# A change to a kernel

A Trainium2 kernel in raw Bass. Each change is traced through the code before it is run; then its result is given, and at the end why.

## The inputs

From the reference program:

~~~python
D_MODEL = 1024
BATCH = 1
SEQ = 1024
DEPTH = 1
DEC_BATCH = 8
DEC_SEQ = 4
PAST_LEN = 8192
PAGE_SIZE = 128
EPS = 1e-6
R_WIDTH = D_MODEL
R_HEAD = 64
R_HEADS = R_WIDTH // R_HEAD
R_DECAY_LORA = 64
R_AAA_LORA = 64
R_GATE_LORA = 128
R_COLS = 3 * R_WIDTH + R_DECAY_LORA + R_AAA_LORA + R_GATE_LORA
R_LN_EPS = 64e-5
S5_WIDTH = D_MODEL
S5_GROUP = 16
S5_GROUPS = S5_WIDTH // S5_GROUP
S5_STATE = 64
M_WIDTH = 2 * D_MODEL
M_HEAD = 64
M_HEADS = M_WIDTH // M_HEAD
M_GROUPS = 4
M_HPG = M_HEADS // M_GROUPS
M_STATE = 128
M_CONV = 4
M_CONV_DIM = M_WIDTH + 2 * M_GROUPS * M_STATE
SSD_CHUNK = 128
MEM_LEN = 256
XA_HEADS = 4
XA_HEAD_DIM = D_MODEL // XA_HEADS
D_FF = 4 * D_MODEL
N_BRANCH = 3
IN_SIZES = (N_BRANCH * D_MODEL, R_COLS, S5_WIDTH, M_WIDTH, M_CONV_DIM, M_HEADS)
IN_COLS = sum(IN_SIZES)
kernel_name = 'hybrid_rwkv7_s5_ssd_memxattn_step'
~~~

The reference program's inputs, by name, type and shape:

~~~text
x_prompt: float32 [1, 1024, 1024]
x_sample: float32 [8, 4, 1024]
cache_mem_k: float32 [1, 8, 256, 4, 256]
cache_mem_v: float32 [1, 8, 256, 4, 256]
state_rwkv: float32 [1, 8, 16, 64, 64]
state_rwkv_shift: float32 [1, 8, 3328]
state_s5_re: float32 [1, 8, 64, 64]
state_s5_im: float32 [1, 8, 64, 64]
state_conv: float32 [1, 8, 3, 3072]
state_ssm: float32 [1, 8, 32, 64, 128]
mem_prompt: float32 [1, 256, 1024]
norm_mix_pre: float32 [1, 1024]
norm_mix_post: float32 [1, 1024]
norm_xa_pre: float32 [1, 1024]
norm_xa_post: float32 [1, 1024]
norm_mlp_pre: float32 [1, 1024]
norm_mlp_post: float32 [1, 1024]
norm_mem: float32 [1, 1024]
w_in: float32 [1, 1024, 12576]
w_out: float32 [1, 1024, 1024]
rwkv_mu: float32 [1, 3328]
rwkv_w0: float32 [1, 1024]
rwkv_w2: float32 [1, 64, 1024]
rwkv_a0: float32 [1, 1024]
rwkv_a2: float32 [1, 64, 1024]
rwkv_g2: float32 [1, 128, 1024]
rwkv_k_k: float32 [1, 1024]
rwkv_k_a: float32 [1, 1024]
rwkv_r_k: float32 [1, 16, 64]
rwkv_ln_w: float32 [1, 1024]
rwkv_ln_b: float32 [1, 1024]
w_out_rwkv: float32 [1, 1024, 1024]
s5_a_re: float32 [1, 64, 64]
s5_a_im: float32 [1, 64, 64]
s5_log_dt: float32 [1, 64]
s5_b_re: float32 [1, 64, 64, 16]
s5_b_im: float32 [1, 64, 64, 16]
s5_c_re: float32 [1, 64, 16, 64]
s5_c_im: float32 [1, 64, 16, 64]
s5_d: float32 [1, 1024]
s5_w_glu: float32 [1, 1024, 1024]
w_out_s5: float32 [1, 1024, 1024]
m_conv_w: float32 [1, 4, 3072]
m_conv_b: float32 [1, 3072]
m_dt_bias: float32 [1, 32]
m_a_log: float32 [1, 32]
m_d: float32 [1, 32]
m_norm: float32 [1, 2048]
w_out_mamba: float32 [1, 2048, 1024]
xa_wq: float32 [1, 1024, 1024]
xa_wk: float32 [1, 1024, 1024]
xa_wv: float32 [1, 1024, 1024]
xa_wo: float32 [1, 1024, 1024]
mlp_w1: float32 [1, 1024, 4096]
mlp_w2: float32 [1, 4096, 1024]
~~~

## The kernel

This version passes the check below. Parts that the changes do not touch are left out, as marked.

~~~python
from contextlib import ExitStack
import concourse.bass as bass
from concourse import mybir
F32 = mybir.dt.float32
F32R = mybir.dt.float32r
I32 = mybir.dt.int32
ACT = mybir.ActivationFunctionType
ALU = mybir.AluOpType
AX = mybir.AxisListType
P = 128
D = 1024
KD = D // P
# ... lines 13 to 51 left out
    def __init__(self, k, ctx, name, tiles=KD):
# ... lines 53 to 98 left out
    while any(t is not None for t in due):
# ... lines 100 to 110 left out
        S = lambda n: k.keep(f"pw_{n}")
# ... lines 112 to 122 left out
        self.first, self.last, self.pace = self.edges[part], self.edges[part + 1], pace
        return self
    def at(self, b, c=0.0):
# ... lines 126 to 224 left out
        S = lambda n: k.sem(f"s5u_{n}")
# ... lines 226 to 305 left out
        S = lambda n: k.sem(f"s5p_{n}")
        self.rows_in, self.b_in, self.c_in, self.stated, self.d_in = S("rows_in"), S("b_in"), S("c_in"), S("states_in"), S("d_in")
        self.turned, self.turned_off, self.reduced, self.sines, self.spread = S("turned"), S("turned_off"), S("reduced"), S("sines"), S("spread")
        def sb(name, shape):
            return ctx.enter_context(k.nc.sbuf_tensor(f"s5p_{name}", shape, F32))
# ... lines 311 to 470 left out
        self.k, self.v, self.nc, self.at = k, v, k.nc, at
        S = lambda n: k.sem(f"s5w_{n}")
# ... lines 473 to 511 left out
        k, v, nc, bank = self.k, self.v, self.nc, self.k.bank[5]
# ... lines 513 to 535 left out
        v, bank, activation = self.v, self.k.bank[5], self.nc.scalar.activation
# ... lines 537 to 560 left out
class S5Scan:
    def __init__(self, k, v, at):
        self.k, self.v, self.nc, self.at = k, v, k.nc, at
        S = lambda n: k.sem(f"s5s_{n}")
        (self.sam_in, self.u_turned, self.s_turned, self.u_off, self.s_off, self.driven, self.s_driven, self.drive_off, self.s_drive_off, self.ys_done, self.ys_off,
         self.scanned, self.y_done, self.y_off) = (S(n) for n in ("sam_in", "u_turned", "s_turned", "u_off", "s_off", "driven", "s_driven", "drive_off", "s_drive_off",
# ... lines 567 to 571 left out
    def sync(self, sp):
        k, v = self.k, self.v
        for z in range(ZS):
# ... lines 575 to 578 left out
            sp.dma_start(v.U[:, s, :], k.u_dram[:, z, :]).then_inc(self.u_in[s], 16)
# ... lines 580 to 598 left out
    def tensor(self, pe, weights):
        k, v, nc, bank = self.k, self.v, self.nc, self.k.bank
        for z in range(ZS):
            s, q0 = z % 2, z * QP
            uT, ca, wb, toep = v.uT, v.ca[:, s], v.wb[:, s], v.toep[:, s]
            for i in range(2):
# ... lines 605 to 609 left out
                for j in range(4):
                    g = 4 * i + j
                    last = nc.tensor.transpose(bank[i][:, j * P:(j + 1) * P], v.U[:, s, g * P:(g + 1) * P], k.ident[:, :])
# ... lines 613 to 615 left out
            if z:
                pe.wait_ge(self.s_off, z)
# ... lines 618 to 622 left out
            pe.wait_ge(self.u_off, 2 * (z + 1))
            pe.wait_ge(self.s_off, z + 1)
# ... lines 625 to 665 left out
            for i in range(2):
                yield self.at(z, 0.62 + 0.05 * i)
                pe.wait_ge(self.y_off, 2 * (z + 1))
                for j in range(4):
                    t = 4 * i + j
                    last = nc.tensor.transpose(bank[i][:, j * P:(j + 1) * P], v.U[:, s, t * P:(t + 1) * P], k.ident[:, :])
# ... lines 672 to 686 left out
    def scalar(self, act):
        v, bank, activation = self.v, self.k.bank, self.nc.scalar.activation
        for z in range(ZS):
            s = z % 2
            for i in range(2):
# ... lines 692 to 695 left out
                activation(v.uT[:, 4 * i:4 * i + 4, 0:P], bank[i][:, :].rearrange("p (g n) -> p g n", g=4), ACT.Copy).then_inc(self.u_off, 1)
            yield self.at(z, 0.07)
            act.wait_ge(self.s_turned, z + 1)
            activation(v.uT[:, :, P:144], bank[4][:, 0:P].rearrange("p (g n) -> p g n", g=ZG), ACT.Copy).then_inc(self.s_off, 1)
# ... lines 700 to 707 left out
            for i in range(2):
                yield self.at(z, 0.53 + 0.05 * i)
                act.wait_ge(self.y_done, 2 * z + i + 1)
                activation(v.U[:, s, :].rearrange("b (t q h c) -> b t q h c", t=Q5, h=2, c=GC)[:, :, :, i, :],
# ... lines 712 to 762 left out
    def vector(self, dve):
        k, v, nc, tt, bank = self.k, self.v, self.nc, self.nc.vector.tensor_tensor, self.k.bank
        A, B, G, c, s = v.A, v.B, v.G, v.rc[:, :, :], v.rs[:, :, :]
        er, ei = [bank[2 + ri][:, :].rearrange("p (q n) -> p q n", q=QP) for ri in range(2)]
        for z in range(ZS):
# ... lines 768 to 775 left out
            tt(G[:, 0], A[:, :, :], B[:, :, :], ALU.add)
# ... lines 777 to 781 left out
            tt(G[:, 1], A[:, :, :], B[:, :, :], ALU.subtract)
            for ri in range(2):
                yield self.at(z, 0.23 + 0.02 * ri)
                dve.drain()
                for q in range(QP):
                    nc.vector.tensor_tensor_scan(out=G[:, ri, q, :], data0=v.mag8[:, q0 + q:q0 + q + 1].broadcast_to([P, P]), data1=G[:, ri, q, :], initial=0.0,
# ... lines 788 to 790 left out
            tt(A[:, :, :], G[:, 0], c, ALU.mult)
            tt(B[:, :, :], G[:, 1], s, ALU.mult)
# ... lines 793 to 798 left out
            tt(A[:, :, :], G[:, 0], s, ALU.mult)
            tt(B[:, :, :], G[:, 1], c, ALU.mult)
# ... lines 801 to 810 left out
            for ri, (x, y, o) in enumerate(((hr, hi, ALU.subtract), (hi, hr, ALU.add))):
# ... lines 812 to 815 left out
                dve.wait_ge(self.s_off, z + 1)
# ... lines 817 to 833 left out
def project_and_s5(k, pair, columns):
    nc = k.nc
    v = Kernel()
    with ExitStack() as ctx:
        def sb(name, shape):
            return ctx.enter_context(nc.sbuf_tensor(f"s5_{name}", shape, F32))
# ... lines 840 to 859 left out
        v.U, v.uT, v.rc, v.rs, v.G = sb("U", [P, 2, ZG * P]), sb("uT", [P, ZG, 144]), sb("rc", [P, QP, P]), sb("rs", [P, QP, P]), sb("G", [P, 2, QP, P])
        v.A, v.B, v.ta_, v.tb_ = sb("A", [P, QP, P]), sb("B", [P, QP, P]), sb("ta", [P, QP * 64]), sb("tb", [P, QP * 64])
        v.ab, v.tmp, v.ca, v.wb = sb("ab", [P, 2, QP, 8, GC]), sb("tmp", [P, QP, 9, GC]), sb("ca", [P, 2, 2, QP, 9, GC]), sb("wb", [P, 2, 2, QP, P])
        v.yr, v.pw2, v.sa, v.sb = sb("yr", [NB, TS, P]), sb("pw2", [P, 4, QP]), sb("sa", [P, NB, QP]), sb("sb", [P, NB, QP])
        period = 78.0
        at = lambda z, part: (0.65 + z + part) * period
# ... lines 866 to 886 left out
RC = 64
RN = SEQ // RC
KAPPA = 0.6065306597126334
BATCH = 4
class RwkvMasks:
    def __init__(self, k, v, room):
        self.k, self.v, self.nc = k, v, k.nc
        self.within, self.cross, self.strict = [room[:, i * P:(i + 1) * P] for i in range(3)]
        self.ones_made, self.kept = k.sem("rm_ones"), k.sem("rm_kept")
    def vector(self, dve):
        nc, v, k = self.nc, self.v, self.k
        yield 0
        for t in (self.within, self.cross, self.strict, v.reset[:, :]):
            nc.vector.memset(t, 1.0)
        dve.drain()
        nc.vector.memset(v.reset[:, 0:RW:RC], 0.0)
        nc.vector.memset(v.ex[:, :, 0:1], 1.0)
        dve.drain().then_inc(self.ones_made, 1)
        nc.vector.tensor_scalar(v.rest[:, 0:24], k.col["rwkv_mu"][:, 0:24], -1.0, 1.0, ALU.mult, ALU.add)
        nc.vector.tensor_scalar(v.rest[:, 24:32], k.col["rwkv_k_a"], -1.0, 1.0, ALU.mult, ALU.add)
        for h in HEADS:
            nc.vector.tensor_copy(v.eye[h, :], k.ident[h, h])
            nc.vector.tensor_copy(v.ones[h, :], k.ones64[h, h])
            nc.vector.scalar_tensor_tensor(out=v.centre[h, :], in0=k.ones64[h, h], scalar=-1.0 / 64, in1=k.ident[h, h], op0=ALU.mult, op1=ALU.add)
            nc.vector.tensor_copy(v.m_a[h, RC:2 * RC], k.upper[h, h])
            nc.vector.tensor_copy(v.m_k[h, RC:2 * RC], k.upper[h, h])
        yield 12
        dve.wait_ge(self.kept, 1)
        for h in HEADS:
            nc.vector.tensor_copy(v.m_a[h, 0:RC], self.within[h, h])
            nc.vector.tensor_copy(v.m_k[h, 0:RC], self.strict[h, h])
            nc.vector.tensor_copy(v.m_cross[h, :], self.cross[h, h])
        dve.drain()
    def pool(self, pool):
        def keep(at, pattern, base, mult):
            pool.affine_select(out=at, in_=at, compare_op=ALU.is_ge, fill=0.0, base=base, pattern=pattern, channel_multiplier=mult)
            return pool.drain()
        def blocks(t):
            return t.rearrange("p (a c) -> p a c", c=16)
        yield 1
        pool.wait_ge(self.ones_made, 1)
        keep(blocks(self.within), [[-16, 8], [0, 16]], 0, 1)
        keep(blocks(self.within), [[16, 8], [0, 16]], 15, -1)
        keep(self.within, [[1, P]], -1, -1)
        keep(blocks(self.cross), [[16, 8], [0, 16]], -1, -1)
        keep(self.strict, [[1, P]], -1, -1).then_inc(self.kept, 1)
class RwkvLora:
    def __init__(self, k, v, raw, d):
        self.k, self.v, self.nc, self.raw, self.d = k, v, k.nc, raw, d
        self.in_, self.mixed = [k.sem(f"rl_in{i}") for i in range(2)], k.sem("rl_mixed")
    def sync(self, sp):
        yield 0
        for i in range(2):
            sp.dma_start(self.raw[:, i, 1:1 + SEQ], self.k.proj[(24 + i) * P:(25 + i) * P, 0:SEQ]).then_inc(self.in_[i], 16)
    def vector(self, dve):
        nc, v, raw, d = self.nc, self.v, self.raw, self.d
        yield 10
        nc.vector.memset(raw[:, :, 0:1], 0.0)
        for i in range(2):
            dve.wait_ge(self.in_[i], 16)
            dve.drain()
            nc.vector.tensor_tensor(d[:, i, :], raw[:, i, 0:SEQ], raw[:, i, 1:1 + SEQ], ALU.subtract)
            dve.drain()
            mu = self.k.col["rwkv_mu"][:, 24 + i:25 + i]
            nc.vector.scalar_tensor_tensor(out=v.lora[:, i, :], in0=d[:, i, :], scalar=mu, in1=raw[:, i, 1:1 + SEQ], op0=ALU.mult, op1=ALU.add).then_inc(self.mixed, 1)
    def scalar(self, act):
        v, nc = self.v, self.nc
        yield 11
        act.wait_ge(self.mixed, 1)
        nc.scalar.activation(v.lora[0:64, 0, :], v.lora[0:64, 0, :], ACT.Tanh)
        act.wait_ge(self.mixed, 2)
        nc.scalar.activation(v.lora[:, 1, :], v.lora[:, 1, :], ACT.Sigmoid)
RW = RC * 8
ROUNDS = 2 * RP
# ... lines 961 to 967 stand in the diff
    return r * EACH[who] + sum(who in w for _, w in INVERSION[:s + 1])
def heads(mm, out, weights, x, **flags):
    mm(out[0:64, :], weights[0:64, :], x[0:64, :], **flags)
    return mm(out[64:128, :], weights[64:128, :], x[64:128, :], **flags)
def swapped(mm, out, weights, x, **flags):
    mm(out[64:128, :], weights[0:64, :], x[0:64, :], **flags)
    return mm(out[0:64, :], weights[64:128, :], x[64:128, :], **flags)
class Prepare:
    def __init__(self, k, v):
        self.k, self.v, self.nc = k, v, k.nc
        S = lambda n: k.sem(f"rp_{n}")
        self.in_, self.lw, self.w_sig, self.la, self.a_ready, self.mixed, self.k_sq, self.k_sum = (
            S("in"), S("lw"), S("w_sig"), S("la"), S("a_ready"), S("mixed"), S("k_sq"), S("k_sum"))
        self.zeroed, self.scaled, self.a_scaled = S("zeroed"), S("scaled"), S("a_scaled")
        self.k_rs, self.cum, self.decays, self.bon, self.bon_sum, self.bon_off, self.mats = (
            S("k_rs"), S("cum"), S("decays"), S("bon"), S("bon_sum"), S("bon_off"), S("mats"))
    def sync(self, sp, r):
        if r >= ROUNDS:
            return
        if r >= 1:
            sp.wait_ge(self.mixed, 3 * r)
        j, n = divmod(r, 2)
        for i in range(3):
            row = (i * 8 + j) * P
            if n == 0:
                sp.dma_start(self.v.raw[:, i, 1:1 + RW], self.k.proj[row:row + P, 0:RW]).then_inc(self.in_, 16)
            else:
                sp.dma_start(self.v.raw[:, i, :], self.k.proj[row:row + P, RW - 1:2 * RW]).then_inc(self.in_, 16)
    def tensor(self, pe, r, slot, gated):
        if not 0 <= r < ROUNDS:
            return
        k, v, bank = self.k, self.v, self.k.bank[7]
        j, n = divmod(r, 2)
        at, T = slice(n * RW, (n + 1) * RW), v.T
        if slot == 0:
            if r >= 1:
                pe.wait_ge(self.bon_off, r)
            if r >= 4:
                pe.wait_ge(gated, r - 3)
            for h in range(2):
                last = self.nc.tensor.matmul(bank[HEADS[h], :], v.w2a2[0:64, j * P + 64 * h:j * P + 64 * h + 64], v.lora[0:64, 0, at], start=True, stop=True)
            last.then_inc(self.lw, 1)
        elif slot == 2:
            pe.wait_ge(self.w_sig, r + 1)
            for h in range(2):
                last = self.nc.tensor.matmul(bank[HEADS[h], :], v.w2a2[64:128, j * P + 64 * h:j * P + 64 * h + 64], v.lora[64:128, 0, at], start=True, stop=True)
            last.then_inc(self.la, 1)
        elif slot == 6:
            pe.wait_ge(self.a_ready, r + 1)
            pe.wait_ge(self.k_sq, r + 1)
            heads(self.nc.tensor.matmul, bank, v.ones, T[5], start=True, stop=True).then_inc(self.k_sum, 1)
        elif slot == 12:
            pe.wait_ge(self.k_rs, r + 1)
            pe.wait_ge(self.bon, r + 1)
            heads(self.nc.tensor.matmul, bank, v.ones, T[6], start=True, stop=True).then_inc(self.bon_sum, 1)
    def scalar(self, act, r, slot):
        if not 0 <= r < ROUNDS:
            return
        k, v, bank, activation = self.k, self.v, self.k.bank[7], self.nc.scalar.activation
        j, T = r // 2, v.T
        if slot < 3:
            i = (1, 0, 2)[slot]
            if slot == 0:
                if r >= 1:
                    act.wait_ge(self.mats, r)
                act.wait_ge(self.in_, 48 * (r + 1))
                act.wait_ge(self.zeroed, r // 2 + 1)
            activation((T[1], T[6], T[7])[i], v.raw[:, i, 0:RW], ACT.Copy, scale=k.col["rwkv_mu"][:, i * 8 + j:i * 8 + j + 1]).then_inc(self.scaled, 1)
# ... lines 1036 to 1058 left out
    def vector(self, dve, r, slot, read):
# ... lines 1060 to 1065 left out
        D, V = (T[5], T[6], T[7]), v.V[:, x, :, :].rearrange("p c t -> p (c t)")
# ... lines 1067 to 1069 left out
        elif slot in (3, 4, 5):
            i = (1, 0, 2)[slot - 3]
            dve.wait_ge(self.scaled, 3 * r + slot - 2)
            if i == 2 and r >= 3:
                dve.wait_ge(read, 8 * (r - 2))
            stt(out=V if i == 2 else pm[:, i, :], in0=raw[:, i, 1:1 + RW], scalar=v.rest[:, i * 8 + j:i * 8 + j + 1], in1=(T[1], D[1], D[2])[i],
# ... lines 1076 to 1086 left out
            dve.drain()
            stt(out=T[6], in0=pm[:, 0, :], scalar=col["rwkv_r_k"][:, j:j + 1], in1=T[7], op0=ALU.mult, op1=ALU.mult).then_inc(self.bon, 1)
        elif slot == 11:
            dve.wait_ge(self.k_rs, r + 1)
            dve.wait_ge(self.decays, r + 1)
            stt(out=T[1], in0=pm[:, 1, :], scalar=col["rwkv_k_k"][:, j:j + 1], in1=T[5], op0=ALU.mult, op1=ALU.mult)
        elif slot == 12:
            tt(T[2], T[2], T[4], ALU.mult)
        elif slot == 13:
            dve.wait_ge(self.bon_sum, r + 1)
            tt(v.bonus[:, r % 4, :], k.bank[7][:, :], V, ALU.mult).then_inc(self.bon_off, 1)
        elif slot == 14:
            if r >= 3:
                dve.wait_ge(read, 8 * (r - 2))
            tt(v.AR[:, x, :, RC:2 * RC], chunked(pm[:, 0, :]), v.ex[:, :, 1:1 + RC], ALU.mult)
        elif slot == 15:
            self.nc.vector.tensor_copy(v.PC[:, x, :], v.ex[:, :, RC])
            dve.drain()
        elif slot == 16:
            stt(out=v.AR[:, x, :, 0:RC], in0=chunked(T[1]), scalar=-1.0, in1=v.ex[:, :, 0:RC], op0=ALU.mult, op1=ALU.mult)
        elif slot == 17:
            tt(v.B[:, x, :, :], chunked(T[1]), chunked(T[2]), ALU.mult)
        elif slot == 18:
            tt(v.K[:, x, :, :], chunked(T[7]), chunked(T[4]), ALU.mult)
            dve.drain().then_inc(self.mats, 1)
class Invert:
    def __init__(self, k, v):
        self.k, self.v, self.nc = k, v, k.nc
        self.pes, self.vs, self.as_ = [[k.sem(f"ri_{e}{p}") for p in range(2)] for e in ("pe", "dve", "act")]
    def banks(self, p):
        return self.k.bank[3 + 2 * p], self.k.bank[4 + 2 * p]
    def tensor(self, pe, r, slot, mats):
        if not 0 <= r < ROUNDS or slot not in STEPS:
            return
        mm, k, v = self.nc.tensor.matmul, self.k, self.v
        s, p = STEPS[slot]
        step, x, z, w = INVERSION[s][0], v.inv[p], r % 3, r % 2
        b0, b1 = self.banks(p)
        if slot == 0:
            pe.wait_ge(mats, r + 1)
        done_v, done_a = (evacuated(r, s - 1, "v"), evacuated(r, s - 1, "a")) if s else (r * EACH["v"], r * EACH["a"])
        if done_v:
            pe.wait_ge(self.vs[p], done_v)
        if done_a:
            pe.wait_ge(self.as_[p], done_a)
        for i in range(BATCH):
            c, q, q2 = p * BATCH + i, slice(i * RC, (i + 1) * RC), slice(2 * i * RC, 2 * (i + 1) * RC)
            AR, B, K, V, A = v.AR[:, z, c, :], v.B[:, z, c, :], v.K[:, z, c, :], v.V[:, z, c, :], v.ABR[:, w, c, 0:RC]
            if step == "gram":
                heads(mm, b0[:, q2], B, AR, start=True, stop=True)
                last = swapped(mm, b1[:, q2], K, AR, start=True, stop=True)
            elif step == "rows_kb":
                swapped(mm, b0[:, q], K, v.eye, start=True, stop=True)
                last = heads(mm, b1[:, q], B, v.eye, start=True, stop=True)
            elif step == "rows_vd":
                swapped(mm, b0[:, q], V, v.eye, start=True, stop=True)
                last = heads(mm, b1[:, q], A, v.eye, start=True, stop=True)
            elif step == "square":
                heads(mm, b0[:, q], A, x.D[:, i, :], start=True, stop=True)
                last = heads(mm, b1[:, q], x.D[:, i, :], A, start=True, stop=True)
            elif step == "fourth":
                heads(mm, b0[:, q2], x.A2[:, i, :], x.DY[:, i, :], start=True, stop=True)
                last = heads(mm, b1[:, q], x.DY[:, i, 0:RC], x.A2[:, i, :], start=True, stop=True)
            elif step == "eighth":
                heads(mm, b0[:, q], x.A4[:, i, :], x.X[:, i, :], start=True, stop=True)
                last = heads(mm, b1[:, q], x.D4[:, i, :], x.A4[:, i, :], start=True, stop=True)
            elif step == "by8":
                last = heads(mm, b0[:, q], x.A8[:, i, :], x.X[:, i, :], start=True, stop=True)
# ... lines 1155 to 1163 stand in the diff
            return
        s, p = STEPS[slot]
        if "v" not in INVERSION[s][1]:
            return
        tt, copy, v = self.nc.vector.tensor_tensor, self.nc.vector.tensor_copy, self.v
        step, x, w, c = INVERSION[s][0], v.inv[p], r % 2, slice(p * BATCH, (p + 1) * BATCH)
        b0, b1 = self.banks(p)
        view = lambda bank: bank[:, 0:BATCH * RC].rearrange("p (i n) -> p i n", n=RC)
        wide = lambda bank: bank[:, :].rearrange("p (i n) -> p i n", n=2 * RC)
        mask = lambda m: m[:, :].unsqueeze(1).broadcast_to([P, BATCH, m.shape[1]])
        N = v.N[:, w, c, :]
        if slot == 0 and r >= 2:
            dve.wait_ge(read, 8 * (r - 1))
        if step == "square":
            dve.wait_ge(self.as_[p], evacuated(r, s - 1, "a"))
            tt(x.DY[:, :, RC:2 * RC], x.D[:, :, :], mask(v.eye), ALU.add)
        dve.wait_ge(self.pes[p], r * len(INVERSION) + s + 1)
        if step == "gram":
            tt(v.ABR[:, w, c, :], wide(b0), mask(v.m_a), ALU.mult)
            tt(x.O[:, :, :], wide(b0)[:, :, 0:RC], mask(v.m_cross), ALU.mult)
            last = tt(v.KX[:, w, c, :], wide(b1), mask(v.m_k), ALU.mult)
        elif step == "square":
            last = copy(x.DY[:, :, 0:RC], view(b0))
        elif step == "fourth":
            copy(x.D4[:, :, :], wide(b0)[:, :, 0:RC])
            dve.wait_ge(self.vs[p], evacuated(r, s - 1, "v"))
            last = tt(x.X[:, :, :], wide(b0)[:, :, RC:2 * RC], x.DY[:, :, RC:2 * RC], ALU.add)
        elif step in ("eighth", "by8"):
            dve.wait_ge(self.vs[p], evacuated(r, s - 1, "v"))
            last = tt(x.X[:, :, :], view(b0), x.X[:, :, :], ALU.add)
        elif step == "turn":
            last = copy(x.F[:, :, :], view(b0))
        else:
            dve.wait_ge(self.as_[p], evacuated(r, s - 1, "a"))
            last = tt(N, view(b1 if step == "cross2" else b0), x.G[:, :, :], ALU.add)
        last.then_inc(self.vs[p], 1)
    def scalar(self, act, r, slot):
        if not 0 <= r < ROUNDS or slot not in STEPS:
            return
        s, p = STEPS[slot]
        if "a" not in INVERSION[s][1]:
            return
        v = self.v
        step, x, c = INVERSION[s][0], v.inv[p], slice(p * BATCH, (p + 1) * BATCH)
        b0, b1 = self.banks(p)
        copy = lambda dst, bank: self.nc.scalar.activation(dst, bank[:, 0:BATCH * RC].rearrange("p (i n) -> p i n", n=RC), ACT.Copy)
        act.wait_ge(self.pes[p], r * len(INVERSION) + s + 1)
        if step == "rows_kb":
            copy(v.K[:, r % 3, c, :], b0)
            last = copy(v.B[:, r % 3, c, :], b1)
        elif step == "rows_vd":
            copy(x.D[:, :, :], b1)
            last = copy(v.V[:, r % 3, c, :], b0)
        elif step == "square":
            last = copy(x.A2[:, :, :], b1)
        elif step == "fourth":
# ... lines 1220 to 1236 stand in the diff
        return n - n // 16
    def tensor(self, pe, r, slot, vs, as_):
        if not 0 <= r < ROUNDS:
            return
        mm, v, w, z = self.nc.tensor.matmul, self.v, r % 2, r % 3
        both, state, out = self.k.bank[0], self.k.bank[1], self.k.bank[2]
        c, sub = divmod(slot, 3)
        n = 8 * r + c
        if c < 8:
            o, ST = out[:, c * RC:(c + 1) * RC], v.ST[:, c % 2, :]
            AR, B, K, V, N, KX, BR = v.AR[:, z, c, :], v.B[:, z, c, :], v.K[:, z, c, :], v.V[:, z, c, :], v.N[:, w, c, :], v.KX[:, w, c, :], v.ABR[:, w, c, RC:2 * RC]
            if sub == 0:
                if c == 0:
                    for p in range(2):
                        pe.wait_ge(vs[p], (r + 1) * EACH["v"])
                        pe.wait_ge(as_[p], (r + 1) * EACH["a"])
# ... lines 1253 to 1270 stand in the diff
                    pe.wait_ge(self.st_mm, self.carried(n))
# ... lines 1272 to 1284 stand in the diff
    def vector(self, dve, r, slot):
        if not 0 <= r < ROUNDS:
# ... lines 1287 to 1302 stand in the diff
            if r % 2:
                act.wait_ge(self.turned, r // 2 + 1)
                if r >= 2:
                    act.wait_ge(self.out, 32 * (r // 2))
                self.nc.scalar.activation(v.SO[:, :], self.k.bank[1][:, 0:RC], ACT.Copy).then_inc(self.t_off, 1)
            act.wait_ge(self.read, 8 * r + 8)
            if r >= 2:
                act.wait_ge(stored[r % 2], 16 * (r // 2))
            self.nc.scalar.activation(v.y[:, r % 2, :], self.k.bank[2][:, :], ACT.Copy).then_inc(self.y_off, 1)
    def sync(self, sp, r):
        if not 0 <= r < ROUNDS or r % 2 == 0:
            return
        j = r // 2
        sp.wait_ge(self.t_off, j + 1)
        for h in range(2):
            at = slice(64 * h, 64 * h + 64)
            sp.dma_start(self.k.out["rwkv_prompt"][0, 0, 2 * j + h], self.v.SO[at, :]).then_inc(self.out, 16)
class Finish:
    def __init__(self, k, v):
        self.k, self.v, self.nc = k, v, k.nc
        S = lambda n: k.sem(f"rf_{n}")
        self.summed, self.centred, self.squared, self.varsum, self.logged, self.rstd, self.gate, self.gated, self.stored = (
            S("summed"), S("centred"), S("squared"), S("varsum"), S("logged"), S("rstd"), S("gate"), S("gated"), [S("stored0"), S("stored1")])
    def tensor(self, pe, r, slot, bon_off, y_off):
        if not 0 <= r < ROUNDS:
            return
        k, v, bank = self.k, self.v, self.k.bank[7]
        j, n = divmod(r, 2)
        if slot == 15:
            pe.wait_ge(bon_off, min(ROUNDS, r + 4))
            if r:
                pe.wait_ge(self.gated, r)
            pe.wait_ge(y_off, r + 1)
            heads(self.nc.tensor.matmul, bank, v.centre, v.y[:, r % 2, :], start=True, stop=True).then_inc(self.summed, 1)
        elif slot == 19:
            pe.wait_ge(self.centred, r + 1)
            pe.wait_ge(self.squared, r + 1)
            heads(self.nc.tensor.matmul, bank, v.ones, v.F[0], start=True, stop=True).then_inc(self.varsum, 1)
        elif slot == 23:
            pe.wait_ge(self.logged, r + 1)
            self.nc.tensor.matmul(bank[:, :], v.g2[:, j * P:(j + 1) * P], v.lora[:, 1, n * RW:(n + 1) * RW], start=True, stop=True).then_inc(self.gate, 1)
    def vector(self, dve, r, slot):
        if not 0 <= r < ROUNDS:
            return
        k, v, bank = self.k, self.v, self.k.bank[7]
        tt, ts, stt = self.nc.vector.tensor_tensor, self.nc.vector.tensor_scalar, self.nc.vector.scalar_tensor_tensor
        j, y = r // 2, v.y[:, r % 2, :]
        if slot == 22:
            dve.wait_ge(self.rstd, r + 1)
            dve.wait_ge(self.centred, r + 1)
            stt(out=y, in0=y, scalar=k.col["rwkv_ln_w"][:, j:j + 1], in1=v.F[1], op0=ALU.mult, op1=ALU.mult)
        elif slot == 24:
            dve.drain()
            stt(out=y, in0=y, scalar=k.col["rwkv_ln_b"][:, j:j + 1], in1=v.bonus[:, r % 4, :], op0=ALU.add, op1=ALU.add)
        elif slot == 26:
            dve.wait_ge(self.gate, r + 1)
            dve.drain()
            tt(y, y, bank[:, :], ALU.mult).then_inc(self.gated, 1)
    def scalar(self, act, r, slot):
        if not 0 <= r < ROUNDS:
            return
        v = self.v
        if slot == 17:
            act.wait_ge(self.summed, r + 1)
            self.nc.scalar.activation(v.F[0], self.k.bank[7][:, :], ACT.Square).then_inc(self.squared, 1)
            self.nc.scalar.activation(v.y[:, r % 2, :], self.k.bank[7][:, :], ACT.Copy).then_inc(self.centred, 1)
        elif slot == 20:
            act.wait_ge(self.varsum, r + 1)
            if r:
                act.wait_ge(self.gated, r)
            self.nc.scalar.activation(v.F[1], self.k.bank[7][:, :], ACT.Ln, bias=self.k.eps[:, 2:3], scale=1.0 / 64).then_inc(self.logged, 1)
            act.wait_ge(self.logged, r + 1)
            self.nc.scalar.activation(v.F[1], v.F[1], ACT.Exp, scale=-0.5).then_inc(self.rstd, 1)
# ... lines 1376 to 1381 left out
def rwkv_rounds(k, v, prepare):
    nc = k.nc
    invert, scan, finish = Invert(k, v), Scan(k, v), Finish(k, v)
    with nc.Block() as block:
# ... lines 1386 to 1403 left out
        def _(dve):
            for q in range(-1, ROUNDS + 2):
                for slot in range(SLOTS):
                    invert.vector(dve, q, slot, scan.read)
                    scan.vector(dve, q - 1, slot)
                    prepare.vector(dve, q + 1, slot, scan.read)
# ... lines 1410 to 1420 left out
        self.W, self.x, self.kind, self.dst, self.gate, self.prev, self.after = W, x, kind, dst, gate, prev, after
class Sums:
    def __init__(self, k, ctx, tag, pair, inputs, jobs, banks, pace, columns):
        self.k, self.nc, self.pair, self.inputs, self.jobs, self.banks, self.pace, self.columns = k, k.nc, pair, inputs, jobs, banks, pace, columns
        self.base = len(columns.blocks)
        S = lambda n: k.sem(f"{tag}_{n}")
        two = lambda n: [S(f"{n}{s}") for s in range(2)]
# ... lines 1428 to 1433 left out
        def sb(name, shape, dtype):
            return ctx.enter_context(k.nc.sbuf_tensor(f"{tag}_{name}", shape, dtype))
# ... lines 1436 to 1443 left out
    def at(self, b, c=0.0):
# ... lines 1445 to 1461 left out
        for i, (src, after) in enumerate(self.inputs):
# ... lines 1463 to 1490 left out
    def store(self, act):
        for b, j in enumerate(self.jobs):
            yield self.at(b + 1, 0.3 if j.kind == "copy" else 1.8)
# ... lines 1494 to 1561 left out
    def evacuate_scalar(self, act):
        n = len(self.banks)
        for b, j in enumerate(self.jobs):
            if j.kind not in ("copy", "sigmoid"):
# ... lines 1566 to 1574 left out
            act.drain().then_inc(self.done if j.kind == "copy" else self.sig, 1)
    def evacuate_vector(self, dve):
        tt, n, sig = self.nc.vector.tensor_tensor, len(self.banks), 0
        for b, j in enumerate(self.jobs):
            if j.kind == "copy":
# ... lines 1580 to 1602 left out
class RwkvSamples:
    RECUR, TOKEN, FINISH = 80, 76, 396
    def __init__(self, k, v, region, small, begun, tails):
        self.k, self.v, self.nc, self.begun, self.tails = k, v, k.nc, begun, tails
        S = lambda n: k.sem(f"rx_{n}")
# ... lines 1608 to 1620 left out
        N = 64
        self.st, self.tmp, self.sw = [region[:, 4096 * i:4096 * (i + 1)].rearrange("p (i j) -> p i j", j=N) for i in range(3)]
        self.vt = region[:, 12288:12288 + TS * 6 * N].rearrange("p (t a n) -> p t a n", t=TS, a=6)
        self.yv = region[:, 13824:13824 + TS * N].rearrange("p (t n) -> p t n", t=TS)
        self.sa = region[:, 14080:14080 + N]
# ... lines 1626 to 1663 left out
    def tensor(self, pe):
        k, v, nc, bank = self.k, self.v, self.nc, self.k.bank
        T, W = self.T, RP * NS
# ... lines 1667 to 1753 left out
    def vector(self, dve):
        k, nc, T, W, bank = self.k, self.nc, self.T, RP * NS, self.k.bank
# ... lines 1756 to 1805 left out
        N = 64
        st, tmp, sw, vt = self.st, self.tmp, self.sw, self.vt
        Q = N // 4
        row = lambda t, a: vt[:, t, a, :].unsqueeze(1).broadcast_to([P, Q, N])
        colv = lambda x: x.unsqueeze(2).broadcast_to([P, Q, N])
# ... lines 1811 to 1879 left out
        S = lambda n: k.sem(f"tail_{n}")
# ... lines 1881 to 1904 left out
        sp.wait_ge(self.out, 16 * (3 + NB))
    def tensor(self, pe, mixed):
        for i, (a, n) in enumerate(self.groups):
            yield self.at(i)
            if i == 0:
                pe.wait_ge(self.in_, 32)
            if i == 1:
                pe.wait_ge(mixed, 1)
            if i >= 2:
                pe.wait_ge(self.copied, i - 1)
            for q in range(n):
                last = self.nc.tensor.transpose(self.k.bank[(3, 0)[i % 2]][0:TAIL, q * P:(q + 1) * P], self.tile[:, a + q, :], self.k.ident[:, :])
            last.then_inc(self.turned, 1)
    def vector(self, dve):
        for i, (a, n) in enumerate(self.groups):
            yield self.at(i) + 0.7
            dve.wait_ge(self.turned, i + 1)
            if i == self.shifts:
                dve.wait_ge(self.out, 32)
            c = a if a < RT else a - RT
            self.nc.vector.tensor_copy(self.rows[:, c * P:(c + n) * P], self.k.bank[(3, 0)[i % 2]][0:TAIL, 0:n * P]).then_inc(self.copied, 1)
def branch_sums(k, v, columns):
    nc, w = k.nc, k.w
    block = lambda W, b: W[:, b * P:(b + 1) * P]
    wm, wg, ws = w["w_out_mamba"][0], w["s5_w_glu"][0], w["w_out_s5"][0]
    gates = k.gates.rearrange("(g a p) t -> g a p t", g=3, p=P)
    jobs = [Job(block(wm[0:D], b), 0, "copy", k.m_dram[:, b, :]) for b in range(KD)]
    jobs += [Job(block(wg, b), 1, "sigmoid", k.glu_dram[:, b, :], prev=k.s5_dram[:, b, :]) for b in range(KD)]
    jobs += [Job(block(wm[D:MW], b), 2, "add_gate", k.m_dram[:, b, :], gate=gates[2, b], prev=k.m_dram[:, b, :], after=b) for b in range(KD)]
    jobs += [Job(block(ws, b), 3, "gate_add", k.m_dram[:, b, :], gate=gates[1, b], prev=k.m_dram[:, b, :], after=2 * KD + b) for b in range(KD)]
    inputs = [(k.ym_dram[:, 0:KD, :], ()), (k.s5_dram, ()), (k.ym_dram[:, KD:MZ, :], ()), (k.glu_dram, (2 * KD - 2, 2 * KD - 1))]
    with ExitStack() as ctx:
        pair = Pair(k, ctx, "sum_x")
        region = ctx.enter_context(nc.sbuf_tensor("sum_region", [P, 14144], F32))
        sums = Sums(k, ctx, "sum", pair, inputs, jobs, k.bank[4:8], 13.0, columns)
        late = 12.0
        tails = Tails(k, region, sums.x_lo)
        samples = RwkvSamples(k, v, region, sums.spare, sums.x_lo, tails)
        with nc.Block() as block:
            @block.sync
            def _(sp):
                weave(sums.load_x(sp), sums.weights(sp), sums.previous(sp), sums.gates(sp), later(samples.store(sp), late))
            @block.gpsimd
            def _(pool):
                weave(later(samples.sync(pool), late), tails.sync(pool))
            @block.tensor
            def _(pe):
                weave(sums.multiply(pe), later(samples.tensor(pe), late), tails.tensor(pe, samples.mixed))
            @block.scalar
            def _(act):
                weave(sums.high(act), sums.x_high(act), sums.evacuate_scalar(act), sums.store(act), later(samples.scalar(act), late))
            @block.vector
            def _(dve):
                weave(sums.low(dve), sums.x_low(dve), sums.evacuate_vector(dve), later(samples.vector(dve), late), tails.vector(dve))
    release_kept(k)
def rwkv(k, v):
    nc = k.nc
    with ExitStack() as ctx:
        def sb(name, shape):
            return ctx.enter_context(nc.sbuf_tensor(f"r_{name}", shape, F32))
        v.lora = sb("lora", [P, 2, SEQ])
        v.m_a, v.m_k, v.m_cross, v.eye, v.ones = sb("m_a", [P, 2 * RC]), sb("m_k", [P, 2 * RC]), sb("m_cross", [P, RC]), sb("eye", [P, RC]), sb("ones", [P, RC])
        v.centre = sb("centre", [P, RC])
        v.reset, v.rest = sb("reset", [P, RW]), sb("rest", [P, 32])
        v.AR, v.B, v.K, v.V = sb("AR", [P, 3, 8, 2 * RC]), sb("B", [P, 3, 8, RC]), sb("K", [P, 3, 8, RC]), sb("V", [P, 3, 8, RC])
        r0, r1 = k.ring[:, 0, :], k.ring[:, 1, :]
        v.N = r0[:, 0:1024].rearrange("p (w c n) -> p w c n", w=2, n=RC)
        v.ABR = r0[:, 1024:3072].rearrange("p (w c n) -> p w c n", w=2, n=2 * RC)
# ... lines 1973 to 1979 stand in the diff
        v.T = [work[:, i, :] for i in range(8)]
        v.inv = []
        for p in range(2):
            x = Kernel()
            m = sb(f"inv{p}", [P, 11, BATCH, RC])
            x.O, x.D, x.A2, x.A4, x.D4, x.A8, x.X, x.F, x.G = [m[:, i, :, :] for i in range(9)]
            x.DY = m[:, 9:11, :, :].rearrange("p a b n -> p (a b n)").rearrange("p (i n) -> p i n", n=2 * RC)
            v.inv.append(x)
        flat = m[:, :, :, :].rearrange("p a b n -> p (a b n)")
        d = work[:, 0:4, :].rearrange("p (a b) t -> p a (b t)", a=2)
        masks, lora = RwkvMasks(k, v, work[:, 4, :]), RwkvLora(k, v, flat[:, 0:2 * (1 + SEQ)].rearrange("p (a t) -> p a t", a=2), d)
        prepare = Prepare(k, v)
        with nc.Block() as block:
            @block.sync
            def _(sp):
                weave(lora.sync(sp))
                prepare.sync(sp, 0)
            @block.gpsimd
            def _(pool):
                weave(masks.pool(pool))
            @block.vector
            def _(dve):
                weave(masks.vector(dve), lora.vector(dve))
            @block.scalar
            def _(act):
                weave(lora.scalar(act))
        rwkv_rounds(k, v, prepare)
GH = 8
CH = SEQ // P
class MambaSteps:
    def __init__(self, k, m):
        self.k, self.m, self.nc = k, m, k.nc
        S = lambda n: k.sem(f"mdt_{n}")
        (self.loaded, self.dt_in, self.made, self.expd, self.logd, self.summed, self.scanned, self.decayed, self.weighed, self.turned, self.masks, self.endd,
         self.acum_out, self.off, self.d_in) = (S(n) for n in ("loaded", "dt_in", "made", "exp", "log", "summed", "scanned", "decayed", "weighed", "turned",
                                                               "masks", "endd", "acum_out", "off", "d_in"))
    def sync(self, sp):
        k, m = self.k, self.m
        yield 0
        for i, n in enumerate(("m_dt_bias", "m_a_log", "m_d")):
            sp.dma_start(m.hv[:, i:i + 1], k.w[n][0].rearrange("(h a) -> h a", a=1)).then_inc(self.loaded, 16)
        sp.dma_start(m.dtT, k.dt_dram).then_inc(self.dt_in, 16)
        yield 25
        sp.wait_ge(self.scanned, 1)
        sp.dma_start(k.acum_dram, m.acum).then_inc(self.acum_out, 16)
    def pool(self, pool):
        m = self.m
        yield 2
        pool.wait_ge(self.masks, 1)
        for first, pattern, base, mult in ((True, [[-TS, NB], [0, TS]], 0, 1), (False, [[TS, NB], [0, TS]], TS - 1, -1),
                                           (False, [[TS, NB], [1, TS]], 0, -1)):
            v = m.causal[:, :].rearrange("s (b t) -> s b t", t=TS)
            pool.affine_select(out=v, in_=v, compare_op=ALU.is_ge, fill=0.0, base=base, pattern=pattern, channel_multiplier=mult)
            pool.drain()
        for pattern, base, mult in (([[-TS, NB]], 0, 1), ([[TS, NB]], TS - 1, -1)):
            pool.affine_select(out=m.mine[:, :], in_=m.mine[:, :], compare_op=ALU.is_ge, fill=0.0, base=base, pattern=pattern,
                               channel_multiplier=mult)
            pool.drain()
        pool.engine_nop().then_inc(self.made, 1)
    def vector(self, dve):
        k, m, nc = self.k, self.m, self.nc
        tt = nc.vector.tensor_tensor
        t0, t1, ac, asm = m.t0, m.t1, m.acum[:, 0:SEQ].rearrange("h (c t) -> h c t", t=P), m.acum[:, SEQ:NT].rearrange("h (b t) -> h b t", t=TS)
        yield 1
        for t in (m.causal[:, :], m.mine[:, :]):
            nc.vector.memset(t, 1.0)
        dve.drain().then_inc(self.masks, 1)
        nc.vector.memset(m.reset, 1.0)
# ... lines 2048 to 2134 left out
        S = lambda n: k.sem(f"ms_{n}")
# ... lines 2136 to 2181 left out
        cv, bank = m.cv, k.bank
# ... lines 2183 to 2266 left out
        tt, cw, pad, bank = nc.vector.tensor_tensor, k.col["m_conv_w"], m.pad, k.bank
# ... lines 2268 to 2359 left out
        def sb(name, shape):
            return ctx.enter_context(nc.sbuf_tensor(f"m1_{name}", shape, F32))
# ... lines 2362 to 2395 left out
class MambaGroups:
    ORDER = (4, 5, 0, 1, 2, 3)
    CONV = (0.8, 1.6, 3.0, 4.0, 5.0, 6.0)
    N = 4 * CH
    def __init__(self, k, m, period, first):
        self.k, self.m, self.nc, self.period, self.first = k, m, k.nc, period, first
        S = lambda n: k.sem(f"mg_{n}")
        two = lambda n: [S(f"{n}{s}") for s in range(2)]
# ... lines 2404 to 2411 left out
    def at(self, n, part=0.0):
# ... lines 2413 to 2416 left out
    def end(self):
        return self.at(self.N, 5)
# ... lines 2419 to 2429 left out
    def load_decays(self, sp):
        for n in range(self.N):
# ... lines 2432 to 2458 left out
    def rows_tensor(self, pe):
        k, m, nc = self.k, self.m, self.nc
        for n in range(self.N):
# ... lines 2462 to 2473 left out
    def chunk_tensor(self, pe):
        k, m, nc = self.k, self.m, self.nc
        for n in range(self.N):
# ... lines 2477 to 2515 left out
    def conv_vector(self, dve):
# ... lines 2517 to 2520 left out
        for ci in range(24):
# ... lines 2522 to 2525 left out
            step = 0.2 if g else 0.1
# ... lines 2527 to 2536 left out
            for t in range(1, 4):
                yield self.conv_at(ci) + step * t * self.period
# ... lines 2539 to 2542 left out
    def rows_vector(self, dve):
        k, m, tt = self.k, self.m, self.nc.vector.tensor_tensor
        for n in range(self.N):
# ... lines 2546 to 2556 left out
    def chunk_vector(self, dve):
# ... lines 2558 to 2565 left out
        for n in range(self.N):
# ... lines 2567 to 2578 left out
            if n + 1 < self.N:
# ... lines 2580 to 2622 left out
    def chunk_scalar(self, act):
        k, m, activation = self.k, self.m, self.nc.scalar.activation
        for n in range(self.N):
# ... lines 2626 to 2668 left out
    def grow_pool(self, pool):
        m = self.m
        for n in range(self.N):
# ... lines 2672 to 2681 left out
        def sb(name, shape):
            return ctx.enter_context(nc.sbuf_tensor(f"m2_{name}", shape, F32))
# ... lines 2684 to 2715 left out
    columns = Columns(k, pair, parts, [k.w["w_out_mamba"][0][0:D, b * P:(b + 1) * P] for b in range(2)], split, k.bank[6:8])
    project_and_s5(k, pair, columns)
    with ExitStack() as ctx:
        def sb(name, shape):
            return ctx.enter_context(nc.sbuf_tensor(f"m_{name}", shape, F32))
# ... lines 2721 to 2741 left out
        S = lambda n: k.sem(f"bp_{n}")
# ... lines 2743 to 2796 left out
        S = lambda n: k.sem(f"bg_{n}")
# ... lines 2798 to 2877 left out
        S = lambda n: k.sem(f"bn_{n}")
# ... lines 2879 to 2985 left out
class PromptAttention:
    def __init__(self, k, products, work, region):
        self.k, self.nc, self.pr, self.times, self.pair, self.work = k, k.nc, products, products.times, products.pair, work
        S = lambda n: k.sem(f"pa_{n}")
# ... lines 2990 to 2997 left out
        self.tiles = [(0, 0), (0, 1), (1, 0), (1, 1), (1, 2), (2, 0), (2, 1), (2, 2)]
        T = self.times.start
        step = (34.0, 29.0, 18.0)
        self.start = [T[7 + p] + 2 + step[p] * i for p, i in self.tiles]
# ... lines 3002 to 3020 left out
        nc, bank = self.nc, self.k.bank
# ... lines 3022 to 3056 left out
        nc, bank, scale = self.nc, self.k.bank, 256 ** -0.5
# ... lines 3058 to 3088 left out
        nc, bank, scale = self.nc, self.k.bank, 256 ** -0.5
# ... lines 3090 to 3107 left out
        S = lambda n: k.sem(f"sa_{n}")
# ... lines 3109 to 3112 left out
        at = 7192
# ... lines 3114 to 3148 left out
        nc, bank = self.nc, self.k.bank
# ... lines 3150 to 3254 left out
class BackMlp:
# ... lines 3256 to 3258 left out
        S = lambda n: k.sem(f"ml_{n}")
# ... lines 3260 to 3270 left out
        self.visits, self.hidden_at, self.last_split, at, hv, n, ups = [], {}, {}, self.times.start[12], 0, 0, 0
# ... lines 3272 to 3292 left out
        self.of = [v for v in self.visits for _ in range(v.halves)]
        self.tiles = [(f, i) for f, c in enumerate(self.FINAL) for i in range(3)]
# ... lines 3295 to 3455 left out
    def turn(self, pe):
        for n, f, i, g, t, size, at in self.turns():
# ... lines 3458 to 3465 left out
        for n, f, i, g, t, size, at in self.turns():
# ... lines 3467 to 3474 left out
        for n, f, i, g, t, size, at in self.turns():
# ... lines 3476 to 3483 left out
def back(k, pair):
    nc, w = k.nc, k.w
    with ExitStack() as ctx:
        def sb(name, shape):
            return ctx.enter_context(nc.sbuf_tensor(f"b_{name}", shape, F32))
# ... lines 3489 to 3508 left out
        with nc.Block() as block:
# ... lines 3510 to 3516 left out
            def _(pe):
                weave(products.multiply(pe, ready), norms.tensor(pe), norms.tensor2(pe), prompt.tensor(pe), samples.tensor(pe), samples.probs_tensor(pe),
                      mlp.multiply(pe), mlp.sums(pe), mlp.turn(pe))
# ... lines 3520 to 3534 left out
        S = lambda n: k.sem(f"ft_{n}")
# ... lines 3536 to 3539 left out
        def sb(name, shape):
            return ctx.enter_context(k.nc.sbuf_tensor(f"ft_{name}", shape, F32))
# ... lines 3542 to 3561 left out
        transpose, bank = self.nc.tensor.transpose, self.k.bank
# ... lines 3563 to 3649 left out
        S = lambda n: k.sem(f"fm_{n}")
# ... lines 3651 to 3653 left out
        def sb(name, shape):
            return ctx.enter_context(k.nc.sbuf_tensor(f"fm_{name}", shape, F32))
# ... lines 3656 to 3690 left out
        nc, bank = self.nc, self.k.bank
# ... lines 3692 to 3723 left out
        nc, bank = self.nc, self.k.bank
# ... lines 3725 to 3735 left out
        nc, bank = self.nc, self.k.bank
# ... lines 3737 to 3790 left out
    def act(name, scope, tiles=KD):
# ... lines 3792 to 3812 left out
        def sb(name, shape):
            return ctx.enter_context(nc.sbuf_tensor(name, shape, F32))
# ... lines 3815 to 3819 left out
        k.bank = [ctx.enter_context(nc.psum_tensor(f"bank{i}", [P, 512], F32)) for i in range(8)]
# ... lines 3821 to 3876 left out
        outs[name] = nc.dram_tensor(f"out_{name}_dram", shape, _mybir.dt.from_np(_np.dtype("float32")), kind="ExternalOutput").ap()
# ... lines 3878 to 3880 left out
~~~

## The check

Each version is built for the chip and then run in the instruction-level simulator with its race detector on. The run must end, and the outputs must be finite and agree with the reference within bounds. A version can fail by a data race, a semaphore race, a deadlock, NaN or inf, wrong values, a read of memory that it has not written, or a refusal by the build. The simulator fills memory that was never written with NaN and refuses most reads of bytes that still belong to an earlier tile.

## Change 1, to the kernel above

~~~diff
--- before.py
+++ after.py
@@ -961,7 +961,7 @@
 SLOTS = 28
 HEADS = (slice(0, 64), slice(64, 128))
 INVERSION = [("gram", "v"), ("rows_kb", "a"), ("rows_vd", "a"), ("square", "va"), ("fourth", "va"), ("eighth", "va"), ("by8", "v"),
-             ("turn", "va"), ("cross1", "v"), ("cross2", "v"), ("cross3", "v")]
+             ("turn", "va"), ("cross1", "va"), ("cross2", "va"), ("cross3", "v"), ("through", "a")]
 STEPS = {p + (0 if s == 0 else 2 * s + 1): (s, p) for s in range(len(INVERSION)) for p in range(2)}
 EACH = {w: sum(w in who for _, who in INVERSION) for w in "va"}
 def evacuated(r, s, who):
@@ -1155,9 +1155,16 @@
             elif step == "turn":
                 heads(mm, b0[:, q], x.O[:, i, :], x.X[:, i, :], start=True, stop=True)
                 last = heads(mm, b1[:, q], x.X[:, i, :], v.eye, start=True, stop=True)
+            elif step == "cross1":
+                heads(mm, b0[:, q], x.F[:, i, :], x.G[:, i, :], start=True, stop=True)
+                last = heads(mm, b1[:, q], AR[:, 0:RC], v.eye, start=True, stop=True)
+            elif step == "cross2":
+                heads(mm, b1[:, q], x.F[:, i, :], v.N[:, w, c, :], start=True, stop=True)
+                last = swapped(mm, b0[:, q], v.KX[:, w, c, 0:RC], V, start=True, stop=True)
+            elif step == "cross3":
+                last = heads(mm, b0[:, q], x.F[:, i, :], v.N[:, w, c, :], start=True, stop=True)
             else:
-                y = x.G[:, i, :] if step == "cross1" else v.N[:, w, c, :]
-                last = heads(mm, (b1 if step == "cross2" else b0)[:, q], x.F[:, i, :], y, start=True, stop=True)
+                last = heads(mm, b1[:, q], x.A2[:, i, :], v.N[:, w, c, :], start=True, stop=True)
         last.then_inc(self.pes[p], 1)
     def vector(self, dve, r, slot, read):
         if not 0 <= r < ROUNDS or slot not in STEPS:
@@ -1220,17 +1227,22 @@
             last = copy(x.A4[:, :, :], b1)
         elif step == "eighth":
             last = copy(x.A8[:, :, :], b1)
+        elif step == "turn":
+            last = copy(x.G[:, :, :], b1)
+        elif step == "cross1":
+            last = copy(x.A2[:, :, :], b1)
+        elif step == "cross2":
+            last = copy(v.KX[:, r % 2, c, 0:RC], b0)
         else:
-            last = copy(x.G[:, :, :], b1)
+            last = copy(v.AR[:, r % 3, c, 0:RC], b1)
         last.then_inc(self.as_[p], 1)
 class Scan:
     def __init__(self, k, v):
         self.k, self.v, self.nc = k, v, k.nc
         S = lambda n: k.sem(f"rs_{n}")
-        self.r_mm, self.r_off, self.u_mm, self.u_off, self.s_mm, self.s_off, self.read = (
-            S("r_mm"), S("r_off"), S("u_mm"), S("u_off"), S("s_mm"), S("s_off"), S("read"))
+        self.u_mm, self.u_off, self.s_mm, self.s_off, self.read = S("u_mm"), S("u_off"), S("s_mm"), S("s_off"), S("read")
         self.y_off, self.turned, self.t_off, self.out = S("y_off"), S("turned"), S("t_off"), S("out")
-        self.kx_mm, self.vk_mm, self.st_mm, self.kv_mm = S("kx_mm"), S("vk_mm"), S("st_mm"), S("kv_mm")
+        self.vk_mm, self.st_mm, self.kv_mm = S("vk_mm"), S("st_mm"), S("kv_mm")
     def updates(self, r, c):
         return r * 8 + c
     def carried(self, n):
@@ -1253,18 +1265,17 @@
                     if r:
                         pe.wait_ge(self.y_off, r)
                 if n % 16 == 0:
-                    swapped(mm, both[:, 0:RC], KX[:, 0:RC], V, start=True, stop=True).then_inc(self.r_mm, 1)
+                    heads(mm, both[:, 0:RC], N, KX[:, 0:RC], start=True, stop=True).then_inc(self.u_mm, 1)
                 else:
                     if c == 0:
-                        swapped(mm, both[:, 0:RC], KX[:, 0:RC], V, start=True, stop=False).then_inc(self.kx_mm, 1)
+                        heads(mm, both[:, 0:RC], N, KX[:, 0:RC], start=True, stop=False)
                     pe.wait_ge(self.s_off, self.updates(r, c))
-                    pe.wait_ge(self.kx_mm, self.carried(n))
-                    heads(mm, both[:, 0:RC], AR[:, 0:RC], ST, start=False, stop=True).then_inc(self.r_mm, 1)
+                    heads(mm, both[:, 0:RC], AR[:, 0:RC], ST, start=False, stop=True).then_inc(self.u_mm, 1)
                     heads(mm, state[:, 0:RC], v.eye, ST, start=True, stop=False).then_inc(self.st_mm, 1)
+                if c:
+                    pe.wait_ge(self.read, n)
                 swapped(mm, o, V, KX[:, RC:2 * RC], start=True, stop=False).then_inc(self.vk_mm, 1)
             elif sub == 1:
-                pe.wait_ge(self.r_off, n + 1)
-                heads(mm, both[:, 0:RC], N, v.R, start=True, stop=True).then_inc(self.u_mm, 1)
                 pe.wait_ge(self.vk_mm, n + 1)
                 if n % 16:
                     heads(mm, o, ST, AR[:, RC:2 * RC], start=False, stop=False)
@@ -1272,13 +1283,12 @@
                 elif r:
                     pe.wait_ge(self.t_off, r // 2)
                 swapped(mm, state[:, 0:RC], K, V, start=n % 16 == 0, stop=False).then_inc(self.kv_mm, 1)
-            else:
                 pe.wait_ge(self.u_off, n + 1)
                 pe.wait_ge(self.kv_mm, n + 1)
                 heads(mm, state[:, 0:RC], B, v.U, start=False, stop=True).then_inc(self.s_mm, 1)
                 heads(mm, o, v.U, BR, start=False, stop=True).then_inc(self.read, 1)
                 if c < 7:
-                    swapped(mm, both[:, 0:RC], v.KX[:, w, c + 1, 0:RC], v.V[:, z, c + 1, :], start=True, stop=False).then_inc(self.kx_mm, 1)
+                    heads(mm, both[:, 0:RC], v.N[:, w, c + 1, :], v.KX[:, w, c + 1, 0:RC], start=True, stop=False)
         elif slot == 24 and w:
             pe.wait_ge(self.s_off, self.updates(r, 8))
             heads(mm, state[:, 0:RC], v.ST[:, 0, :], v.eye, start=True, stop=True).then_inc(self.turned, 1)
@@ -1287,16 +1297,13 @@
             return
         v, c, sub = self.v, slot // 3, slot % 3
         if c < 8 and sub == 0:
-            dve.wait_ge(self.r_mm, 8 * r + c + 1)
-            self.nc.vector.tensor_copy(v.R[:, :], self.k.bank[0][:, 0:RC]).then_inc(self.r_off, 1)
+            dve.wait_ge(self.u_mm, 8 * r + c + 1)
+            self.nc.vector.tensor_copy(v.U[:, :], self.k.bank[0][:, 0:RC]).then_inc(self.u_off, 1)
     def scalar(self, act, r, slot, stored):
         if not 0 <= r < ROUNDS:
             return
         v, c, sub = self.v, slot // 3, slot % 3
         if c < 8 and sub == 1:
-            act.wait_ge(self.u_mm, 8 * r + c + 1)
-            self.nc.scalar.activation(v.U[:, :], self.k.bank[0][:, 0:RC], ACT.Copy).then_inc(self.u_off, 1)
-        elif c < 8 and sub == 2:
             act.wait_ge(self.s_mm, 8 * r + c + 1)
             self.nc.scalar.activation(v.ST[:, (c + 1) % 2, :], self.k.bank[1][:, 0:RC], ACT.Copy, scale=v.PC[:, r % 3, c:c + 1]).then_inc(self.s_off, 1)
         elif slot == 24:
@@ -1973,7 +1980,7 @@
         v.F = [r0[:, 3072:3584], r0[:, 3584:4096]]
         v.KX = r1[:, 0:2048].rearrange("p (w c n) -> p w c n", w=2, n=2 * RC)
         v.y = r1[:, 3072:4096].rearrange("p (w t) -> p w t", w=2)
-        v.PC, v.ST, v.R, v.U, v.SO = sb("PC", [P, 3, 8]), sb("ST", [P, 2, RC]), sb("R", [P, RC]), sb("U", [P, RC]), sb("SO", [P, RC])
+        v.PC, v.ST, v.U, v.SO = sb("PC", [P, 3, 8]), sb("ST", [P, 2, RC]), sb("U", [P, RC]), sb("SO", [P, RC])
         v.ex = sb("ex", [P, 8, 1 + RC])
         v.bonus, v.raw, v.pm = sb("bonus", [P, 4, RW]), sb("raw", [P, 3, 1 + RW]), sb("pm", [P, 2, RW])
         work = sb("work", [P, 8, RW])
~~~

### Trace

1. The hunks in order.
- `INVERSION`: cross1 and cross2 become "va", and "through" ("a") is added. This touches `STEPS`, `EACH` and `evacuated`.
- `Invert.tensor`: cross1 adds an `AR[:, 0:RC]` transpose into b1, cross2 adds KX·V into b0, and through writes `A2`·`N` into b1.
- `Invert.scalar`: new copies go into `x.A2`, `v.KX[.., 0:RC]` and `v.AR[.., 0:RC]`.
- `Scan.__init__`: `r_mm`, `r_off` and `kx_mm` are removed.
- `Scan.tensor`: bank 0 (`both`) now takes N·KX plus AR·ST. The `kx_mm` wait goes, a `read >= n` wait is added, and sub 2 is merged into sub 1.
- `Scan.vector` copies bank 0 into `v.U`. `Scan.scalar` moves the ST copy to sub 1.
- `v.R` is dropped.

2. Counts. There are 12 steps. Step 11 takes slots 23 and 24, below `SLOTS = 28`. `EACH["v"]` is gram, square, fourth, eighth, by8, turn, cross1, cross2, cross3 = 9. `EACH["a"]` is rows_kb, rows_vd, square, fourth, eighth, turn, cross1, cross2, through = 9. Both consumers wait on `r * len(INVERSION) + s + 1`, so round 0 through waits for 12, and round 1 gram waits for 13. Scan waits for `(r + 1) * EACH`, which now includes the through copy. The counts agree.

3. Do two engines meet in one Invert bank? In cross1 VectorE reads `b0` and ScalarE reads `b1`. In cross2 VectorE reads `view(b1 if step == "cross2" else b0)`, so b1, and ScalarE reads b0. In through only ScalarE reads b1. TensorE waits for both `vs[p]` and `as_[p]` of step s-1 before every step, including gram of the next round. The banks stay separate.

4. Row tiles inside the new steps. `heads` writes partitions 0:64 from row tile 0 and 64:128 from row tile 64. `swapped` crosses them. In cross2, `heads` goes to b1 and `swapped` to b0, so within each bank a quadrant is written by one row tile. Across steps b0 changes from heads (cross1) to swapped (cross2) to heads (cross3), with evacuation waits between. This closes on those waits.

5. In-place overwrites.
- `x.A2`: last read by TensorE in fourth, rewritten at cross1 after `pes[p]`, and read at through after `as_[p]`. It is ordered.
- `v.KX[:, w, c, 0:RC]`: written by VectorE at gram, read by the cross2 matmul, and overwritten by ScalarE after the cross2 `pes` count. `last` there is the final `swapped` matmul. The Trainium skill, "TensorE: Matmul & The Clock Gate", says matmuls start and end in program order, so one increment on the last covers the earlier ones. The next gram write at r+2 waits on `read >= 8 * (r - 1)` for that round. For r+2 that is 8(r+1), and it follows Scan round r, which itself waited on `as_`.
- `v.AR[:, z, c, 0:RC]`: read by TensorE in gram and cross1, overwritten at through after `pes` = 12r+12. `Prepare` rewrites it behind `read >= 8 * (r - 2)` at slot 14.
- `v.N`: through reads it after `vs` reaches the cross3 count, 9r+9.
- VectorE cross2 waits `as_` for cross1, and cross3 waits for cross2. ScalarE issues those in the same slots behind `pes` only, so no cycle forms.

6. Values and layout. The old path was R = KXᵀV + ARᵀ·ST, then U = NᵀR. The new path is U = Nᵀ(KXᵀV) + (AR·N)ᵀ·ST. Cross1 gives A2 = ARᵀ, shape [t, key]. Through gives A2ᵀ·N = AR·N, shape [key, t'], and as weights against ST it gives NᵀARᵀST. KX was formed by `swapped` and V is swapped after rows_vd, so `swapped(KX, V)` returns to the heads layout, as in the old line. gram and cross1 are the last users of the original `AR[:, 0:RC]`, and `KX[:, RC:2 * RC]` is untouched. The algebra holds.

7. The removed `kx_mm` wait. It separated a `swapped` write from a `heads` write into bank 0, which come from different row tiles on the same quadrant. Now every bank 0 matmul is `heads`, so each quadrant sees one row tile and program order suffices. The PSUM group is `start=True` on N·KX, then `start=False` on AR·ST. No other printed start hits bank 0 between them.

8. Bank 0 against the VectorE read. For n = 0, the matmul raises `u_mm` to 1, the copy raises `u_off` to 1, and sub 1 waits `u_off >= 1` before the prefetch matmul for c = 1. For n = 8 (c = 0, r = 1), the `start=True` matmul follows the `u_off >= 8` wait of n = 7 sub 1 on the TensorE queue. For n = 16 the same holds with 16. Each n adds one `u_mm` and one `u_off`. Ordered.

9. `v.U` overwritten while chunk n-1 still reads it? The readers are `B, v.U` and `v.U, BR` in sub 1 of n-1. The copy for n waits `u_mm >= n + 1`, raised by a later matmul, and matmuls end in order. That increment closes it.

10. Bank 2 (`out`) row tiles. Sub 1 of n-1 ends with `heads(mm, o, v.U, BR)`, and sub 0 of n then issues `swapped(mm, o, V, ...)` with `start=True`. Earlier the semaphore waits on R and U did not sit between these either, only `s_off`. The added `pe.wait_ge(self.read, n)` for c > 0 orders them directly: `read` is n after chunk n-1. For c = 0, `y_off >= r` follows `read >= 8r`. The `start=True` clears bits only after chunk n-1's group has ended. `vk_mm >= n + 1` still precedes the `heads` into `o`.

11. Bank 1 (`state`). The eye·ST matmul follows `s_off >= n`, raised by the ScalarE read of bank 1 for n-1. `st_mm` precedes `swapped K, V`, and `kv_mm >= n + 1` precedes `heads B, U`. At n % 16 == 0, for example n = 16, `swapped` starts after `t_off >= 1`. That copy follows `turned`, which follows `s_off >= 16`. At r = 0 there is no earlier Scan user. Nothing is open here.

12. Queue cycles after the merge. TensorE sub 1 needs `u_off`, which VectorE gives in sub 0. TensorE sub 0 of c+1 needs `s_off`, which ScalarE gives in sub 1 of c. Each producer now sits in an earlier slot than before. ScalarE in slot 3c+1 waits on `s_mm` from the same TensorE slot, and TensorE waits in that slot are met by earlier slots. Through at slots 23 and 24 needs `vs` from slots 21 and 22. The ScalarE slot 24 Scan block needs `turned`, from TensorE slot 24 after `s_off` of slot 22, and `read`, done at slot 22. TensorE's through at slot 24 needs only `as_[1]` from slot 20. The TensorE and ScalarE slot loops are left out; the printed waits form no cycle.

13. Legality. Operands are fp32 SBUF weights and moving tiles of [64, 64], and ScalarE copies PSUM to SBUF with shape [P, 4, 64]. No printed line still names `v.R` or a removed semaphore. Space shrinks.

14. Weighing. No fault was found. The riskiest new access is the bank 2 `swapped` write right after the previous `heads` write, closed by `pe.wait_ge(self.read, n)`. Next is the `v.U` rewrite, closed through `u_mm` and matmul order. The reordered products change rounding only. The forecast is that the version passes.

Verdict before the run: it passes the check (chance of passing: 80 in 100).

### Result

The version passed the check. It also gave the right result on a Trainium2 chip.

## Why change 1 passed

A near version failed with a data race:

~~~text
PsumBankConflict: PSUM bank conflict (core 0): PE WRITE(bank2) and the earlier PE WRITE(bank2) both use PSUM bank 2, partitions 64-95, and nothing orders them: the earlier instruction is PE instruction #12428 and engine PE is only synchronized with PE instructions through #12426. PSUM collision: two Tensor Engine matmuls from different row tiles (stationary operands at SBUF partitions 64 and 0, tiling mode 64x64) write the same PSUM bank quadrant (partitions 64-127 and 64-127) without ordering. The PE array runs different row tiles of one tiling mode concurrently; on trn2 this is NRT error 1004 (PSUM_COLLISION) at 4 or more fp32 columns per matmul and silently wrong sums at 1-2 columns.
[cut]
~~~

From that version to this one:

~~~diff
--- before.py
+++ after.py
@@ -1273,4 +1273,6 @@
                     heads(mm, both[:, 0:RC], AR[:, 0:RC], ST, start=False, stop=True).then_inc(self.u_mm, 1)
                     heads(mm, state[:, 0:RC], v.eye, ST, start=True, stop=False).then_inc(self.st_mm, 1)
+                if c:
+                    pe.wait_ge(self.read, n)
                 swapped(mm, o, V, KX[:, RC:2 * RC], start=True, stop=False).then_inc(self.vk_mm, 1)
             elif sub == 1:
~~~

The weakest place is bank 2 (`out`). Chunk n-1 ends its bank 2 writes with `heads(mm, o, v.U, BR, ...).then_inc(self.read, 1)`, whose second matmul writes partitions 64:128 from weights at partition 64. Chunk n opens with `swapped(mm, o, V, KX[:, RC:2 * RC], ...)`, whose first matmul writes 64:128 from weights at partition 0. The deciding rule is in the message and in the Trainium skill, "PSUM — Partial Sum Buffer", which agree: different row tiles of one tiling mode must not write one bank quadrant unordered, and queue order does not separate them.

In the earlier kernel `pe.wait_ge(self.kx_mm, self.carried(n))` protected this pair for c > 0, since `kx_mm` was raised by a matmul issued after the bank 2 write. The change removes that wait.

The near version had only `s_off` left, which follows `s_mm`, raised just before the two bank 2 matmuls. That fits the message: synchronized through #12426, likely the `s_mm` matmul, while #12428, two later, is likely the 64:128 half of `heads(mm, o, v.U, BR)`.

`if c: pe.wait_ge(self.read, n)` closes it, because `read` reaches n when that matmul completes. For c = 0, `pe.wait_ge(self.y_off, r)` does, as the `y_off` of round r-1, which brings the count to r, follows ScalarE's wait for `read` to reach 8r.

The trace in hindsight. Step 10 decided it, naming `pe.wait_ge(self.read, n)`.

Step 10 is false in "only `s_off`": the old code also waited on `kx_mm` there, and that wait ordered the bank 2 pair. Step 7 credited `kx_mm` with bank 0 alone.

Step 12 is false in "needs only `as_[1]` from slot 20": it also waits for `vs[1]` = 9r+9, from slot 22. "Met by earlier slots" is false for `kv_mm`, raised by TensorE in that same slot.

Step 12 rested on left-out TensorE and ScalarE slot loops; the finished run settles that no cycle forms. The pass also settles step 6's reordered products.

To carry over. When a TensorE wait is removed because its own bank no longer mixes row tiles, list every matmul issued before its increment and check whether the wait also separated row-tile writes into another PSUM bank.
